# A change to a kernel

A Trainium2 kernel in Tile. Each change is traced through the code before it is run; then its result is given, and at the end why.

## The inputs

From the reference program:

~~~python
D_MODEL = 1024
BATCH = 1
SEQ = 512
DEPTH = 2
CHUNK = 64
N_META = 16
N_A_LAYERS = DEPTH // 2
N_B_LAYERS = DEPTH - N_A_LAYERS
D_RNN = 3 * D_MODEL // 2
N_LRU_BLOCKS = 16
LRU_BLOCK = D_RNN // N_LRU_BLOCKS
LRU_C = 8.0
CONV_A_WIDTH = 4
N_FOX_HEADS = 16
FOX_HEAD_DIM = D_MODEL // N_FOX_HEADS
Q_BLOCK = 128
D_FF = ((8 * D_MODEL // 3 + 255) // 256) * 256
CONV_F_WIDTH = 3
DN_ALPHA = (2 * DEPTH) ** 0.25
DN_BETA = (8 * DEPTH) ** -0.25
LN_EPS = 1e-5
kernel_name = "yoco_rglru_fox_convffn_deepnorm"
_drawn_inputs = setup_inputs
def setup_inputs(seed: int = 0) -> dict:
    key = jax.random.key(seed)
    ks = jax.random.split(key, 24)
    f32 = jnp.float32
    d = D_MODEL
    def nrm(k, shape, scale):
        return jax.random.normal(k, shape, f32) * scale
    u = jax.random.uniform(ks[9], (N_A_LAYERS, D_RNN), f32, 0.9, 0.999)
    a0 = u ** (1.0 / LRU_C)
    lam = jnp.log(a0) - jnp.log1p(-a0)
    kv_w = jnp.concatenate([
        nrm(ks[11], (d, d), d ** -0.5),
        nrm(ks[12], (d, d), d ** -0.5 * DN_BETA),
        nrm(ks[13], (d, N_FOX_HEADS), d ** -0.5),
    ], axis=1)
    return {
        "x": nrm(ks[0], (BATCH, SEQ, d), 1.0),
        "meta": nrm(ks[1], (N_META, d), 1.0),
        "a_w_in": nrm(ks[2], (N_A_LAYERS, d, 2 * D_RNN), d ** -0.5),
        "a_conv_w": nrm(ks[3], (N_A_LAYERS, CONV_A_WIDTH, D_RNN), CONV_A_WIDTH ** -0.5),
        "a_conv_b": nrm(ks[4], (N_A_LAYERS, D_RNN), 0.02),
        "a_w_r": nrm(ks[5], (N_A_LAYERS, N_LRU_BLOCKS, LRU_BLOCK, LRU_BLOCK), LRU_BLOCK ** -0.5),
        "a_b_r": nrm(ks[6], (N_A_LAYERS, D_RNN), 0.02),
        "a_w_i": nrm(ks[7], (N_A_LAYERS, N_LRU_BLOCKS, LRU_BLOCK, LRU_BLOCK), LRU_BLOCK ** -0.5),
        "a_b_i": nrm(ks[8], (N_A_LAYERS, D_RNN), 0.02),
        "a_lambda": lam,
        "a_w_out": nrm(ks[10], (N_A_LAYERS, D_RNN, d), D_RNN ** -0.5 * DN_BETA),
        "kv_w": kv_w,
        "kv_f_b": jax.random.uniform(ks[14], (N_FOX_HEADS,), f32, 1.0, 4.0),
        "b_w_in": nrm(ks[15], (N_B_LAYERS, d, 2 * d), d ** -0.5),
        "b_w_out": nrm(ks[16], (N_B_LAYERS, d, d), d ** -0.5 * DN_BETA),
        "f_w_in": nrm(ks[17], (DEPTH, d, 2 * D_FF), d ** -0.5),
        "f_conv_w": nrm(ks[18], (DEPTH, CONV_F_WIDTH, 2 * D_FF), CONV_F_WIDTH ** -0.5),
        "f_conv_b": nrm(ks[19], (DEPTH, 2 * D_FF), 0.02),
        "f_w_out": nrm(ks[20], (DEPTH, D_FF, d), D_FF ** -0.5 * DN_BETA),
        "ln1_g": 1.0 + nrm(ks[21], (DEPTH, d), 0.02),
        "ln1_b": nrm(ks[22], (DEPTH, d), 0.02),
        "ln2_g": 1.0 + nrm(ks[23], (DEPTH, d), 0.02),
        "ln2_b": nrm(jax.random.fold_in(key, 99), (DEPTH, d), 0.02),
    }
def setup_inputs(seed=0):
    import zlib
    import numpy as np
    out = dict(_drawn_inputs(seed))
    spreads = {}
    factors = {'a_b_r': 64.0,
     'a_b_i': 58.895,
     'kv_f_b': 166.704,
     'f_conv_b': 6.282,
     'kv_w': 3.006,
     'b_w_in': 4.486,
     'b_w_out': 3.584}
    for name, (base, spread) in spreads.items():
        noise = np.random.default_rng([zlib.crc32(name.encode()), seed]).standard_normal(out[name].shape)
        drawn = base * np.exp(spread * noise) if base else spread * noise
        out[name] = __import__('jax').numpy.asarray(drawn.astype(out[name].dtype))
    for name, factor in factors.items():
        out[name] = (out[name] * factor).astype(out[name].dtype)
    return out
~~~

## The kernel

This version passes the check below. Parts that the changes do not touch are left out, as marked.

~~~python
import math
from contextlib import ExitStack
import concourse.bass as bass
import concourse.tile as tile
from concourse import mybir
from concourse._compat import with_exitstack
F32 = mybir.dt.float32
F32R = mybir.dt.float32r
AF = mybir.ActivationFunctionType
ALU = mybir.AluOpType
AX = mybir.AxisListType
D, SEQ, META = 1024, 512, 16
T = SEQ + META
RNN, FF, HEADS, HD = 1536, 2816, 16, 64
KD, KR, KF = D // 128, RNN // 128, FF // 128
ALPHA = 4.0 ** 0.25
EPS = 1e-5
PAD = 4
SLOT = PAD + T
NG, NL = 45, 3
AHEAD, EARLY, URGENT = 50, 200, 200
FILL = [5] + [4] * 12 + [2, 2, 0]
LRU_NZ = [(0, 0), (1, 0), (0, 1), (1, 1), (2, 1), (1, 2), (2, 2)]
P_ACW, P_ACB, P_BR, P_BI, P_LAM = 0, 48, 60, 72, 84
P_FC = 96
P_LN = P_FC + 2 * 4 * 44
NPRM = P_LN + 2 * 4 * 8
class Slot:
    def __init__(self, ap):
        self.f, self.r = ap.bitcast(F32), ap.bitcast(F32R)
class Memory:
    def __init__(self, pool, n, name):
        self.pool, self.idle, self.count, self.name = pool, list(range(n)), 0, name
    def take(self, dtype):
        p = Place()
        p.owner, p.i = self, self.idle.pop(0)
        self.count += 1
        p.ap = self.pool.tile([128, 2 * SLOT], dtype, tag=f"{self.name}{p.i}", bufs=1, name=f"{self.name}_{self.count}")
        p.slots = [Slot(p.ap[:, :SLOT]), Slot(p.ap[:, SLOT:])]
        return p
class Place:
    def __getitem__(self, j):
        return self.slots[j]
    def free(self):
        self.owner.idle.append(self.i)
@with_exitstack
def trunk(ctx: ExitStack, tc: tile.TileContext, d, out):
    nc = tc.nc
    const = ctx.enter_context(tc.tile_pool(name="const", bufs=1))
    psum = ctx.enter_context(tc.tile_pool(name="psum", bufs=1, space=bass.MemoryType.PSUM))
    mem, loads = Memory(const, NG, "g"), Memory(const, NL, "l")
    turn = [0]
    def fresh_bank(i):
        return psum.tile([128, 512], F32, tag=f"b{i}", bufs=1, name="bank")
    def bank():
        turn[0] += 1
        return fresh_bank((turn[0] - 1) % 8)
    prm = const.tile([128, NPRM], F32, name="prm")
    cst = const.tile([128, 272], F32, name="cst")
    small = const.tile([128, 176], F32, name="small")
    ones = const.tile([128, 128], F32, name="ones")
    fb = const.tile([HEADS, 1], F32, name="fb")
    ident, tri = cst[:, 0:128], cst[:, 128:256]
    eps = small[:, 36:37]
    def col(i):
        return prm[:, i:i + 1]
    def tt(eng, o, a, b, op):
        return eng.tensor_tensor(o, a, b, op=op)
    def stt(o, a, s, b, op0, op1):
        return nc.vector.scalar_tensor_tensor(o, in0=a, scalar=s, in1=b, op0=op0, op1=op1)
    def act(o, i, f, order=None, **k):
        x = nc.scalar.activation(o, i, f, **k)
        if order:
            tc.stamp_issue_order_token(x.ins, order)
        return x
    class Weights:
        def __init__(self, ap, per=8, width=128):
            self.ap, self.per, self.width = ap, per, width
            self.live = {}
        def get(self, i):
            n = i // self.per
            if n not in self.live:
                w = self.per * self.width
                raw, hi, lo = loads.take(F32), mem.take(F32R), mem.take(F32R)
                with tc.high_priority(EARLY):
                    nc.sync.dma_start(raw.ap[:, :w], self.ap[n])
                with tc.high_priority(AHEAD):
                    nc.scalar.copy(hi.ap[:, :w], raw.ap[:, :w])
                    tt(nc.vector, lo.ap[:, :w], raw.ap[:, :w], hi.ap[:, :w].bitcast(F32), ALU.subtract)
                raw.free()
                self.live[n] = hi, lo
            hi, lo = self.live[n]
            s = slice((i % self.per) * self.width, (i % self.per + 1) * self.width)
            return hi.ap[:, s], lo.ap[:, s]
        def ahead(self, n):
            for i in range(n):
                self.get(i * self.per)
        def drop(self, upto):
            for n in sorted(self.live):
                if (n + 1) * self.per <= upto:
                    for p in self.live.pop(n):
                        p.free()
    def mm(ps, w, x, first, last):
        nc.tensor.matmul(ps, lhsT=w, rhs=x, start=first, stop=last)
    def turned(ps, x):
        nc.tensor.transpose(ps, x, ident[:x.shape[0], :x.shape[0]])
    def project(ps, W, base, xs, cols, n=None, k0=0, between={}):
        n = n or len(xs)
        for k, x in enumerate(xs, k0):
            if k in between:
                between[k]()
            wh, wl = W.get(base + k)
            xh, xl = x[0].r[:, cols], x[1].r[:, cols]
            mm(ps, wh, xh, k == 0, False)
            mm(ps, wh, xl, False, False)
            mm(ps, wl, xh, False, k == n - 1)
    def project_all(units, xs, between={}):
        n = len(xs)
        for k, x in enumerate(xs):
            if k in between:
                between[k]()
            for ps, W, base, cols in units:
                project(ps, W, base, [x], cols, n, k)
    def split(p, src, cols, rows=slice(0, 128), func=AF.Copy, **k):
        act(p[0].r[rows, cols], src, AF.Copy)
        tt(nc.vector, p[1].r[rows, cols], src, p[0].f[rows, cols], ALU.subtract)
    def split_half(p, src, cols):
        act(p[0].r[:, cols], src, AF.Copy, scale=0.5)
        stt(p[1].r[:, cols], src, 0.5, p[0].f[:, cols], ALU.mult, ALU.subtract)
    def tok(a, n):
        return slice(PAD + a, PAD + a + n)
    A = slice(PAD, SLOT)
# ... lines 133 to 152 left out
    def log1p_series(o, e, t1, t2):
        nc.vector.tensor_scalar(t1, e, 2.0, None, op0=ALU.add)
        nc.vector.reciprocal(t2, t1)
        tt(nc.vector, t1, e, t2, ALU.mult)
        tt(nc.vector, t2, t1, t1, ALU.mult)
        nc.vector.tensor_scalar(o, t2, 1.0 / 15.0, None, op0=ALU.mult)
        for n in (13, 11, 9, 7, 5, 3):
            stt(o, o, 1.0 / n, t2, ALU.add, ALU.mult)
        stt(o, o, 1.0, t1, ALU.add, ALU.mult)
        nc.vector.tensor_scalar(o, o, 2.0, None, op0=ALU.mult)
    m8, p4 = small[:, 0:12], small[:, 12:24]
    def decay_rates():
        lam = prm[:, P_LAM:P_LAM + KR]
        w0, w1, w2, w3 = (small[:, 40 + 12 * i:52 + 12 * i] for i in range(4))
        act(w0, lam, AF.Abs)
        act(w0, w0, AF.Exp, scale=-1.0)
        log1p_series(w3, w0, w1, w2)
        nc.vector.tensor_scalar(w1, lam, -1.0, 0.0, op0=ALU.mult, op1=ALU.max)
        tt(nc.vector, w1, w1, w3, ALU.add)
        nc.vector.tensor_scalar(m8, w1, -8.0, None, op0=ALU.mult)
        nc.vector.tensor_scalar(p4, w1, 4.0, None, op0=ALU.mult)
        nc.sync.dma_start(cst, d["cst"])
        nc.sync.dma_start(fb, d["fb"])
    class Norm:
        def __init__(self, old, old32, halves, layer, which, tail, keep=True, last=False):
            self.old, self.old32, self.halves, self.tail, self.keep, self.last = old, old32, halves, tail, keep, last
            self.base = P_LN + (layer * 4 + which * 2) * 8
            self.rp = None
        def r(self, m, c):
            return self.rp[m // 2][m % 2].f[:, c]
        def add(self, m, h, ps, first, final):
            t0, n = self.halves[h]
            c = tok(t0, n)
            if self.rp is None:
                self.rp = [mem.take(F32) for _ in range(KD // 2)]
            r = self.r(m, c)
            early = KD - self.tail
            if final and m >= early:
                tt(nc.vector, r, r, ps[:, :n], ALU.add)
            elif first and self.old32:
                stt(r, self.old32[m // 2][m % 2].f[:, c], ALPHA, ps[:, :n], ALU.mult, ALU.add)
            elif first:
                hi, lo = self.old[m].slots
                stt(r, lo.f[:, c], ALPHA, ps[:, :n], ALU.mult, ALU.add)
                stt(r, hi.f[:, c], ALPHA, r, ALU.mult, ALU.add)
            else:
                tt(nc.vector, r, r, ps[:, :n], ALU.add)
            if not final:
                return
            if m == 0 and h == 0:
                self.S, self.Q, self.X = mem.take(F32), mem.take(F32), [mem.take(F32), mem.take(F32)]
            S, s = self.S[0].f[:, c], self.S[1].f[:, c]
            if m == 1:
                tt(nc.gpsimd, S, self.r(0, c), r, ALU.add)
            elif 1 < m < early:
                tt(nc.vector if m == early - 1 else nc.gpsimd, S, S, r, ALU.add)
            if m >= early:
                self.square(m, h, c)
                tt(nc.vector, S, S, r, ALU.add)
        def center(self, h, first):
            t0, n = self.halves[h]
            c = tok(t0, n)
            early = KD - self.tail
            S, s = self.S[0].f[:, c], self.S[1].f[:, c]
            mean = bank()[:, :n]
            mm(mean, ones, S, True, True)
            act(s, mean, AF.Copy, scale=KD / early)
            stt(S, s, -float(early), S, ALU.mult, ALU.add)
            for k in range(early):
                tt(nc.vector, self.r(k, c), self.r(k, c), s, ALU.subtract)
                self.square(k, h, c)
            for k in range(early, KD):
                r = self.r(k, c)
                if not first:
                    tt(nc.vector, r, r, s, ALU.subtract)
                elif self.old32:
                    stt(r, self.old32[k // 2][k % 2].f[:, c], ALPHA, s, ALU.mult, ALU.subtract)
                else:
                    hi, lo = self.old[k].slots
                    stt(r, lo.f[:, c], ALPHA, s, ALU.mult, ALU.subtract)
                    stt(r, hi.f[:, c], ALPHA, r, ALU.mult, ALU.add)
            act(small[:, 38:39], self.X[h][1].f[:, c.start:c.start + 1], AF.Sqrt)
        def square(self, m, h, c):
            r, q = self.r(m, c), self.Q[0].f[:, c]
            e = nc.vector if m >= KD - self.tail else nc.gpsimd
            if m == 0:
                act(q, r, AF.Square)
            else:
                x = self.X[h][m % 2].f[:, c]
                act(x, r, AF.Square)
                tt(e, q, q, x, ALU.add)
        def places(self, h):
            n = self.halves[h][1]
            blocks = -(-n // 128)
            w = -(-n // blocks // 32) * 32
            return w, [min(i * w, n - w) for i in range(blocks)]
        def measure(self, h):
            t0 = self.halves[h][0]
            w, at = self.places(h)
            B = len(at)
            self.b = bank()
            ps = self.b[:, 496:]
            for q, src in enumerate((self.S[0], self.Q[0])):
                for i, o in enumerate(at):
                    mm(ps[:w, 4 * q + i:4 * q + i + 1], src.f[:, PAD + t0 + o:PAD + t0 + o + w], ones[:, 0:1], True, True)
            few = small[:, 144 + 16 * h:160 + 16 * h]
            sh, v = few[:w, 0:B], few[:w, 4:4 + B]
            nc.vector.tensor_copy(sh, ps[:w, 0:B])
            tt(nc.vector, v, sh, sh, ALU.mult)
            tt(nc.vector, v, ps[:w, 4:4 + B], v, ALU.subtract)
            act(v, v, AF.Sqrt, bias=eps[:w])
            nc.vector.reciprocal(v, v)
        def spread(self, h, new):
            t0, n = self.halves[h]
            c = tok(t0, n)
            w, at = self.places(h)
            few = small[:, 144 + 16 * h:160 + 16 * h]
            shift, rstd = self.b, bank()
            for o, x in ((shift, few[:w, 0:4]), (rstd, few[:w, 4:8])):
                for i, a in enumerate(at):
                    mm(o[:, a:a + w], x[:, i:i + 1].broadcast_to([w, 128]), ident[:w, :w], True, True)
            s = self.S[1].f[:, c]
            act(s, shift[:, :n], AF.Copy)
            for m in range(KD):
                r = self.r(m, c)
                if m < 3:
                    tt(nc.vector, r, r, shift[:, :n], ALU.subtract)
                else:
                    tt(nc.gpsimd, r, r, s, ALU.subtract)
            for m in range(KD):
                r = self.r(m, c)
                g, b = col(self.base + m), col(self.base + 8 + m)
                stt(r, r, g, rstd[:, :n], ALU.mult, ALU.mult)
                if self.last:
                    act(r, r, AF.Identity, bias=b)
                    nc.sync.dma_start(out[m][:, t0 - META:t0 - META + n], r)
                    continue
                p = new[m]
                act(p[0].r[:, c], r, AF.Identity, bias=b)
                stt(p[1].r[:, c], r, b, p[0].f[:, c], ALU.add, ALU.subtract)
                if self.keep:
                    nc.gpsimd.tensor_scalar(r, r, b, None, op0=ALU.add)
        def fresh(self):
            new = []
            for m in range(KD):
                p = mem.take(F32R)
                for s in p.slots:
                    nc.gpsimd.memset(s.f[:, :PAD], 0.0)
                new.append(p)
            return new
        def close(self):
            keep = self.keep
            for p in ([] if keep else self.rp) + [self.S, self.Q] + self.X:
                p.free()
            return self.rp if keep else None
    def out_unit(W, base, ins, norm, m, h, first, final, held={}, between={}):
        K = len(ins)
        t0, n = norm.halves[h]
        ps, k = held.get((m, h)) or (bank(), 0)
        project(ps[:, :n], W, base + m * K, ins[k:], tok(t0, n), K, k, between)
        norm.add(m, h, ps, first, final)
        if h == 1:
            W.drop(base + (m + 1) * K)
    def out_hold(W, base, ins, norm, m, h, n):
        t0, w = norm.halves[h]
        ps = bank()
        project(ps[:, :w], W, base + m * len(ins), ins[:n], tok(t0, w), len(ins))
        return ps, n
    def out_last(W, base, ins, norm, first, following, held={}):
        cut, K = KD - norm.tail, len(ins)
        for m in range(cut):
            for h in range(2):
                out_unit(W, base, ins, norm, m, h, first, True, held)
        norm.center(0, first)
        for m in range(cut, KD):
            with tc.high_priority(URGENT):
                out_unit(W, base, ins, norm, m, 0, first, True)
            if m == cut:
                norm.center(1, first)
        for V, n in following:
            V.ahead(n)
        new = None if norm.last else norm.fresh()
        for m in range(cut, KD):
            with tc.high_priority(0 if m == cut else URGENT):
                out_unit(W, base, ins, norm, m, 1, first, True, {}, {2 * K // 3: lambda: norm.measure(0)} if m == cut else {})
            if m == cut:
                norm.spread(0, new)
        for p in ins + ((norm.old32 or norm.old) if first else []):
            p.free()
        if norm.last:
            norm.measure(1)
            norm.spread(1, new)
        norm.new = new
        return new
    def rest(norm):
        def measure():
            with tc.high_priority(URGENT):
                norm.measure(1)
        def spread():
            with tc.high_priority(100):
                norm.spread(1, norm.new)
        return {1: measure, 3: spread}
    HALVES = [(0, 272), (272, 256)]
    NEED = [(14, 258), (272, 256)]
    used = {}
    def gbank(first, n):
        used[first] = used.get(first, -1) + 1
        return fresh_bank(first + used[first] % n)
    W_lru, W_gate = Weights(d["w_lru"], per=7), Weights(d["w_gate"])
    xc, ax = [], []
    def recurrent_in(g):
        for m in range(3 * g, 3 * g + 3):
# ... lines 365 to 367 left out
            for t0, n in HALVES:
                ps = gbank(0, 4)
                project(ps[:, :n + 4], W_rec, m * KD, xs, slice(t0, t0 + n + 4))
                c = tok(t0, n)
                act(x.f[:, c], ps[:, 4:n + 4], AF.Identity, scale=col(P_ACW + 36 + m), bias=col(P_ACB + m))
                for j in (2, 1, 0):
                    stt(x.f[:, c], ps[:, j + 1:j + 1 + n], col(P_ACW + 12 * j + m), x.f[:, c], ALU.mult, ALU.add)
                split(p, x.f[:, c], c)
            W_rec.drop((m + 1) * KD)
            xc.append(p)
            ax.append(q)
    def lru(g):
# ... lines 380 to 392 left out
        for mc in range(3):
            m = 3 * g + mc
            r = gates[mc][0].f[:, A]
            act(ax[m][0].f[:, A], r, AF.Exp, scale=m8[:, m:m + 1], order="lru")
            act(r, r, AF.Tanh, scale=p4[:, m:m + 1], order="lru")
        for mc in range(3):
            r = gates[mc][0].f[:, A]
            act(r, r, AF.Sqrt, order="lru")
        for mc in range(3):
            m = 3 * g + mc
            r, i = (s.f[:, A] for s in gates[mc].slots)
            a, x = (s.f[:, A] for s in ax[m].slots)
            stt(r, a, 1.0, r, ALU.add, ALU.mult)
            tt(nc.gpsimd, i, i, x, ALU.mult)
            tt(nc.vector, r, r, i, ALU.mult)
            nc.vector.tensor_tensor_scan(x, a, r, initial=0.0, op0=ALU.mult, op1=ALU.add)
            gates[mc].free()
            xc[m].free()
    ps_in = []
    def gate_project(m):
        q = ax[m]
        for t0, n in HALVES:
            ps = gbank(0, 4)
            c = tok(t0, n)
            project(ps[:, :n], W_gate, m * KD, xs, c)
            if m < KR - 3:
                nc.vector.tensor_copy(q[0].f[:, c], ps[:, :n])
            else:
                act(q[0].f[:, c], ps[:, :n], AF.Gelu_apprx_tanh, order="lru")
        W_gate.drop((m + 1) * KD)
    def gate_finish(m):
        q, p = ax[m], mem.take(F32R)
        if m < KR - 3:
            act(q[0].f[:, A], q[0].f[:, A], AF.Gelu_apprx_tanh, order="lru")
        tt(nc.vector, q[1].f[:, A], q[0].f[:, A], q[1].f[:, A], ALU.mult)
        split(p, q[1].f[:, A], A)
        q.free()
        ps_in.append(p)
    recurrent_in(0)
    decay_rates()
    recurrent_in(1)
    lru(0)
    recurrent_in(2)
    lru(1)
    recurrent_in(3)
    lru(2)
    for m in range(2):
        gate_project(m)
    lru(3)
    for m in range(KR):
        if m >= 2:
            gate_project(m)
        gate_finish(m)
    for p in xs:
        p.free()
    W_fin = [Weights(d[f"w_fin{i}"]) for i in range(2)]
    W_aout, norm = Weights(d["w_aout"]), Norm(None, x32, HALVES, 0, 0, 2)
    held = {(0, i): out_hold(W_aout, 0, ps_in, norm, 0, i, KR - 1) for i in range(2)}
    h = out_last(W_aout, 0, ps_in, norm, True, [(W_fin[0], 3)], held)
    def conv_ffn(layer, before, halves, norm, following):
        h, h32 = before.new, before.rp
        norm.old32 = h32
        W, V = W_fin[layer], Weights(d[f"w_fout{layer}"])
        base = P_FC + layer * 4 * 44
        cols = slice(PAD + halves[0][0], PAD + halves[1][0] + halves[1][1])
        gs, ts = [], {}
        def conv(m, v, half, ps):
            t0, n = halves[half]
            i = base + 22 * v + m
            x = ts[m][v].f[:, tok(t0, n)]
            act(x, ps[:, 2:n + 2], AF.Identity, scale=col(i + 88), bias=col(i + 132))
            stt(x, ps[:, 1:n + 1], col(i + 44), x, ALU.mult, ALU.add)
            stt(x, ps[:, 0:n], col(i), x, ALU.mult, ALU.add)
            if half == 1:
                W.drop((2 * m + v + 1) * KD)
        def part(m, v, half):
            t0, n = halves[half]
            ps = bank()
            return ps[:, :n + 2], W, (2 * m + v) * KD, slice(PAD + t0 - 2, PAD + t0 + n)
        def first_chunks():
            mv = [(m, v) for m in range(2) for v in range(2)]
            for half in range(2):
                units = [part(m, v, half) for m, v in mv]
                project_all(units, h, {} if half else rest(before))
                if half == 0:
                    for m in range(2):
                        ts[m] = mem.take(F32)
                for (m, v), u in zip(mv, units):
                    conv(m, v, half, u[0])
            before.close()
        def gated(m):
            t = ts[m]
            a, b = t[0].f[:, cols], t[1].f[:, cols]
            act(a, a, AF.Gelu_apprx_tanh)
            tt(nc.vector, b, a, b, ALU.mult)
            p = mem.take(F32R)
            split(p, b, cols)
            t.free()
            gs.append(p)
        first_chunks()
        gated(0)
        gated(1)
        half_way = KF // 2
        for m in range(2, KF):
            ts[m] = mem.take(F32)
            for v in range(2):
                for half in range(2):
                    u = part(m, v, half)
                    project(u[0], W, u[2], h, u[3])
                    conv(m, v, half, u[0])
            if m == half_way:
                for k in range(KD):
                    for half in range(2):
                        out_unit(V, 0, gs, norm, k, half, True, False)
                for p in h32 + gs:
                    p.free()
                gs = []
            gated(m)
        for p in h:
            p.free()
        held = {(0, i): out_hold(V, KD * half_way, gs, norm, 0, i, half_way - 1) for i in range(2)}
        return out_last(V, KD * half_way, gs, norm, False, following, held)
    W_f, W_g = Weights(d["w_f"], per=8, width=HEADS), Weights(d["w_g"])
    W_k, W_q = Weights(d["w_k"]), Weights(d["w_q"])
    after = Norm(None, None, HALVES, 0, 1, 2, keep=False)
    h = conv_ffn(0, norm, HALVES, after, [(W_f, 1), (W_k, 1), (W_q, 1), (W_g, 1)])
    R = slice(0, HEADS)
    za, zb, zc, cs = mem.take(F32), mem.take(F32), mem.take(F32), mem.take(F32R)
    def forget(half, ps):
        t0, n = HALVES[half]
        c = tok(t0, n)
        z, e, t1, lg, t2 = (s.f[R, c] for s in (za[0], za[1], zb[0], zb[1], zc[0]))
        act(e, ps[R, :n], AF.Abs, bias=fb)
        act(e, e, AF.Exp, scale=-1.0)
        act(z, ps[R, :n], AF.Identity, bias=fb)
        log1p_series(lg, e, t1, t2)
        stt(z, z, 0.0, lg, ALU.min, ALU.subtract)
        nc.vector.memset(t1, 1.0)
        start = za[1].f[R, c.start - 1:c.start] if half else 0.0
        nc.vector.tensor_tensor_scan(e, t1, z, initial=start, op0=ALU.mult, op1=ALU.add)
        C = [cs[0].r[32 * i:32 * i + HEADS, c] for i in range(4)]
        act(C[0], e, AF.Copy)
        tt(nc.vector, C[1], e, cs[0].f[R, c], ALU.subtract)
        act(C[2], e, AF.Copy, scale=-1.0)
        tt(nc.vector, C[3], cs[0].f[R, c], e, ALU.subtract)
        if half:
            W_f.drop(8)
            for p in (za, zb, zc):
                p.free()
    sg, sg0 = [], const.tile([128, 8, 2], F32, name="sg0")
    def gate_unit(m, half, ps=None):
        t0, n = NEED[half]
        if m % 2 == 0 and half == 0:
            sg.append(mem.take(F32))
        c = tok(t0, n)
        if ps is None:
            ps = gbank(0, 2)
            project(ps[:, :n], W_g, m * KD, h, c)
        o = sg[m // 2][m % 2].f
        act(o[:, c], ps[:, :n], AF.Tanh, scale=0.5)
        if half == 0:
            nc.gpsimd.tensor_copy(sg0[:, m, :], o[:, tok(14, 2)])
        else:
            W_g.drop((m + 1) * KD)
    W_v = Weights(d["w_v"], per=4, width=256)
    VT = [(0, 16)] + [(16 + 128 * i, 128) for i in range(4)]
    V = {}
    def value_unit(quarter, ti):
        ch, c0 = quarter // 2, quarter % 2 * 256
        t0, n = VT[ti]
        ps = gbank(0, 2)[:n, :256]
        c = tok(t0, n)
        for k, x in enumerate(h):
            wh, wl = W_v.get(quarter * KD + k)
            xh, xl = x[0].r[:, c], x[1].r[:, c]
            mm(ps, xh, wh, k == 0, False)
            mm(ps, xl, wh, False, False)
            mm(ps, xh, wl, False, k == KD - 1)
# ... lines 571 to 584 left out
    QB, KB = [[mem.take(F32R) for _ in range(2)] for _ in range(2)]
    PM, MP = mem.take(F32R), mem.take(F32R)
    top, bottom = own = [slice(0, 64), slice(64, 128)]
    for p in QB + KB:
        for hp, s in enumerate(p.slots):
# ... lines 590 to 597 left out
    def pair_unit(j, which, half, ps=None):
# ... lines 599 to 602 left out
        t0, n = (NEED if which else HALVES)[half]
        W = W_q if which else W_k
# ... lines 605 to 620 left out
        for hp in range(2):
# ... lines 622 to 627 left out
    def bias_rows(j):
        for hp in range(2):
            r, o = 2 * j + hp, 64 - 64 * hp
            nc.sync.dma_start(QB[j % 2][hp].f[o + 2:o + 4, :T], cs[0].f[r:r + 33:32, A])
            nc.sync.dma_start(KB[j % 2][hp].f[o:o + 2, :T], cs[0].f[64 + r:97 + r:32, A])
    m0 = const.tile([2, HEADS, META], F32, name="m0")
    st0 = const.tile([2, 3, HEADS], F32, name="st0")
    heads = {}
    def scores(i):
        j, hp = i // 2, i % 2
        ka, qa, kb, qb = pairs[j][0], pairs[j][1], KB[j % 2], QB[j % 2]
        XY = mem.take(F32)
        Z = heads[i - 1][2] if hp else mem.take(F32)
        X, Y, Z0 = XY[0], XY[1], Z[hp]
        P = [None, X.f[:, 0:144], X.f[:, 144:416], Y.f[:, 0:400], Z0.f[:, 0:528]]
        heads[i] = (P, XY, Z)
        bk = [gbank(2, 3) for _ in range(3)]
        place = {(4, 0): (bk[0], 0), (4, 1): (bk[1], 0), (3, 0): (bk[2], 0), (2, 0): (bk[0], 240), (1, 0): (bk[1], 288), (0, 0): (bk[2], 400)}
        st = small[:, 96 + 24 * hp:96 + 24 * hp + 24]
        for ti, (t0, n) in ((4, VT[4]), (3, VT[3]), (2, VT[2]), (1, VT[1]), (0, (14, 2))):
            nk = t0 + n
            parts = [(0, nk)] if nk <= 512 else [(0, 240), (240, 288)]
            q1, q2 = qa[hp].r[:, t0:t0 + n], qb[hp].r[rows[hp], t0:t0 + n]
            sc = []
            for x, (k0, kn) in enumerate(parts):
                pb, c0 = place[ti, x]
                ps = pb[:n, c0:c0 + kn]
                ks = slice(k0, k0 + kn)
                mm(ps, q1, ka[hp].r[:, ks], True, False)
                mm(ps, q2, kb[hp].r[rows[hp], ks], False, True)
                if ti and k0 + kn == nk:
                    dg = ps[:, kn - n:kn]
                    tt(nc.vector, dg, dg, tri[:n, :n], ALU.add)
                sc.append((ps, ks))
            if ti == 0:
                act(m0[:, i, :], sc[0][0], AF.Copy)
                break
            mx, sm, rc = st[:n, ti:ti + 1], st[:n, 8 + ti:9 + ti], st[:n, 16 + ti:17 + ti]
            mx2, sm2 = st[:n, 5:6], st[:n, 13:14]
            nc.vector.tensor_reduce(mx, sc[0][0], axis=AX.X, op=ALU.max, negate=True)
            if len(sc) > 1:
                nc.vector.tensor_reduce(mx2, sc[1][0], axis=AX.X, op=ALU.max, negate=True)
                tt(nc.vector, mx, mx, mx2, ALU.min)
            act(P[ti][:, sc[0][1]], sc[0][0], AF.Exp, bias=mx, accum_out=sm)
            if len(sc) > 1:
                act(P[ti][:, sc[1][1]], sc[1][0], AF.Exp, bias=mx, accum_out=sm2)
                tt(nc.vector, sm, sm, sm2, ALU.add)
            nc.vector.reciprocal(rc, sm)
            (nc.vector if ti < 2 else nc.gpsimd).tensor_scalar(P[ti], P[ti], rc, None, op0=ALU.mult)
            if ti > 2:
                yield
        if hp:
            pairs[j][0].free()
            pairs[j][1].free()
        yield
    def weigh_early(i):
        P = heads[i][0]
        E1, E2 = mem.take(F32R), mem.take(F32R)
        E3 = heads[i - 1][5] if i % 2 else mem.take(F32R)
        heads[i] += (E1, E2, E3)
        b1 = gbank(5, 3)
        for ti in range(1, 5):
            turned(b1[:, (ti - 1) * 128:ti * 128], P[ti][:, 16:144])
        split(E1, b1, slice(0, 512))
        b2 = gbank(5, 3)
        for ti in range(2, 5):
            turned(b2[:, (ti - 2) * 128:(ti - 1) * 128], P[ti][:, 144:272])
        turned(b2[:, 384:512], P[4][:, 400:528])
        split(E2, b2, slice(0, 512))
    def weigh_meta(i):
        P, pm = heads[i][0], PM[i % 2]
        bm = gbank(5, 3)
        for ti in range(1, 5):
            turned(bm[0:16, (ti - 1) * 128:ti * 128], P[ti][:, 0:16])
        act(pm.r[0:16, 0:512], bm[0:16, :], AF.Copy)
        act(pm.r[64:80, 0:512], bm[0:16, :], AF.Copy)
        tt(nc.vector, pm.r[32:48, 0:512], bm[0:16, :], pm.f[0:16, 0:512], ALU.subtract)
    def weigh_late(i):
        P, E3 = heads[i][0], heads[i][5][i % 2]
        b3 = gbank(5, 3)
        for ti in range(3, 5):
            turned(b3[:, (ti - 3) * 128:(ti - 2) * 128], P[ti][:, 272:400])
        act(E3.r[:, 0:256], b3[:, :256], AF.Copy)
        tt(nc.vector, E3.r[:, 256:512], b3[:, :256], E3.f[:, 0:256], ALU.subtract)
        heads[i][1].free()
        if i % 2:
            heads[i][2].free()
    og = []
    def mix(i):
        j, hp = i // 2, i % 2
        P, XY, Z, E1, E2, E3 = heads[i]
        e3 = E3[hp].r
        ch = j // 4
        vc = slice((j % 4) * 128, (j % 4) * 128 + 128)
        o = gbank(5, 3)
        for ti, ph, pl in ((1, E1[0].r[:, 0:512], E1[1].r[:, 0:512]), (2, E2[0].r[:, 0:384], E2[1].r[:, 0:384]),
                           (4, E2[0].r[:, 384:512], E2[1].r[:, 384:512]), (3, e3[:, 0:256], e3[:, 256:512])):
            vh, vl = (s.r[:, vc] for s in V[ti, ch].slots)
            ot = o[:, (ti - 1) * 128:]
            mm(ot[:, :ph.shape[1]], vh, ph, ti == 1, False)
            mm(ot[:, :ph.shape[1]], vh, pl, False, False)
            mm(ot[:, :ph.shape[1]], vl, ph, False, False)
        mm(o, V[0, ch][0].r[0:80, vc], PM[hp].r[0:80, 0:512], False, True)
        s_out = sg[j // 2][j % 2].f
        x = s_out[own[hp], PAD + META:]
        stt(x, x, 1.0, o[own[hp], :], ALU.add, ALU.mult)
        E1.free()
        E2.free()
        if hp:
            E3.free()
            p = mem.take(F32R)
            split_half(p, s_out[:, PAD + META:], slice(PAD + META, SLOT))
            og.append(p)
            if j % 2:
                sg[j // 2].free()
            if j % 4 == 3:
                for ti in range(1, 5):
                    V[ti, ch].free()
    def meta_softmax():
        hb = [2, HEADS, META]
        tt(nc.vector, m0, m0, cst[0:2, 256:272].unsqueeze(1).broadcast_to(hb), ALU.add)
        nc.vector.tensor_reduce(st0[:, 0], m0, axis=AX.X, op=ALU.max)
        tt(nc.vector, m0, m0, st0[:, 0].unsqueeze(2).broadcast_to(hb), ALU.subtract)
        act(m0, m0, AF.Exp)
        nc.vector.tensor_reduce(st0[:, 1], m0, axis=AX.X, op=ALU.add)
        nc.vector.reciprocal(st0[:, 2], st0[:, 1])
        tt(nc.vector, m0, m0, st0[:, 2].unsqueeze(2).broadcast_to(hb), ALU.mult)
    def meta_weigh():
        ps = gbank(5, 3)
        for i in range(HEADS):
            turned(ps[0:16, 2 * i:2 * i + 2], m0[:, i, :])
        pm = MP[0]
        act(pm.r[0:16, 0:32], ps[0:16, 0:32], AF.Copy)
        act(pm.r[64:80, 0:32], ps[0:16, 0:32], AF.Copy)
        tt(nc.vector, pm.r[32:48, 0:32], ps[0:16, 0:32], pm.f[0:16, 0:32], ALU.subtract)
    def meta_mix():
        ps = gbank(5, 3)
        for i in range(HEADS):
            j = i // 2
            mm(ps[:, 2 * i:2 * i + 2], V[0, j // 4][0].r[0:80, (j % 4) * 128:(j % 4) * 128 + 128], MP[0].r[0:80, 2 * i:2 * i + 2], True, True)
        for hp in range(2):
            o = ps[own[hp], 0:32].rearrange("p (j x q) -> p j x q", x=2, q=2)[:, :, hp, :]
            stt(sg0[own[hp]], sg0[own[hp]], 1.0, o, ALU.add, ALU.mult)
        MP.free()
    def meta_rows(j):
        split_half(og[j], sg0[:, j, :], tok(14, 2))
    first = [(W_f, R), (W_k, slice(0, 128)), (W_q, slice(0, 128)), (W_g, slice(0, 128))]
    for half in range(2):
        banks = [bank() for _ in first]
        units = []
        for (W, r), ps in zip(first, banks):
            t0, n = (HALVES if W in (W_f, W_k) else NEED)[half]
            units.append((ps[r, :n], W, 0, tok(t0, n)))
        project_all(units, h, {} if half else rest(after))
        forget(half, banks[0])
        pair_unit(0, 0, half, banks[1])
        pair_unit(0, 1, half, banks[2])
        gate_unit(0, half, banks[3])
    after.close()
    bias_rows(0)
    for ti in range(5):
        value_unit(0, ti)
    step = scores(0)
    def unit(f, *a):
        return lambda: f(*a)
    pair_units = lambda j: [lambda: (bias_rows(j), pair_unit(j, 0, 0))] + [unit(pair_unit, j, w, x) for w, x in ((0, 1), (1, 0), (1, 1))]
    gate_units = lambda m: [unit(gate_unit, m, x) for x in range(2)]
    value_units = lambda q: [unit(value_unit, q, ti) for ti in range(5)]
    todo = gate_units(1) + pair_units(1) + pair_units(2) + value_units(1) + gate_units(2) + pair_units(3) + gate_units(3)
    todo += pair_units(4) + value_units(2) + gate_units(4) + pair_units(5) + gate_units(5) + pair_units(6) + value_units(3)
    todo += pair_units(7) + gate_units(6) + gate_units(7)
    W_bout, norm, held = Weights(d["w_bout"]), Norm(h, None, NEED, 1, 0, 3), {}
    def hold(m, i, n):
        t0, w = NEED[1]
        held[m, 1] = ps, k = gbank(i, n), len(og)
        project(ps[:, :w], W_bout, m * KD, og, tok(t0, w), KD)
    todo += [unit(hold, 0, 0, 2), unit(hold, 1, 0, 2)]
    for f in todo[:2]:
        next(step)
        f()
    next(step)
    todo = todo[2:]
    for i in range(HEADS):
        n = FILL[i]
        now, todo = todo[:n], todo[n:]
        step = scores(i + 1) if i < HEADS - 1 else iter(range(3))
        x = max(1, n - 3)
        parts = [now[:x], now[x:x + 1], now[x + 1:x + 2], now[x + 2:]]
        if i == HEADS - 1:
            parts = [[unit(hold, 2, 2, 3), meta_weigh], [unit(hold, 3, 2, 3)], [meta_mix, unit(hold, 4, 2, 3)], []]
        weigh_early(i)
        for f in parts[0]:
            f()
        next(step)
        weigh_meta(i)
        for f in parts[1]:
            f()
        next(step)
        weigh_late(i)
        for f in parts[2]:
            f()
        if i == HEADS - 1:
            for j in range(7):
                meta_rows(j)
        next(step)
        if i == HEADS - 2:
            meta_softmax()
        for f in parts[3]:
            f()
        mix(i)
    assert not todo
    meta_rows(7)
    turn[0] = 5
    for p in [cs, PM, V[0, 0], V[0, 1]] + QB + KB:
        p.free()
    out_last(W_bout, 0, og, norm, True, [(W_fin[1], 3)], held)
    LAST = [(16, 256), (272, 256)]
    conv_ffn(1, norm, LAST, Norm(None, None, LAST, 1, 1, 2, keep=False, last=True), [])
def _tiles(w, order=None):
    k, m = w.shape
    return w.reshape(k // 128, 128, m // 128, 128).transpose(2, 0, 1, 3)
def _pack(t, per=8):
    n, p, c = t.shape
    return t.reshape(n // per, per, p, c).transpose(0, 2, 1, 3).reshape(n // per, p, per * c)
def _cols(v):
    return v.reshape(-1, 128).T
def _layout(i):
    import numpy as np
    a = {}
    x = np.concatenate([i["meta"], i["x"][0]], axis=0).T
    a["x"] = x.reshape(KD, 128, T)
    win = i["a_w_in"][0]
    a["w_gate"] = _pack(_tiles(win[:, :RNN]).reshape(-1, 128, 128))
    a["w_rec"] = _pack(_tiles(win[:, RNN:]).reshape(-1, 128, 128))
    lru = np.zeros((4, 2, 7, 128, 128), np.float32)
    for g in range(4):
        for t, name in enumerate(("a_w_r", "a_w_i")):
            full = np.zeros((384, 384), np.float32)
            for b in range(4):
                full[96 * b:96 * b + 96, 96 * b:96 * b + 96] = i[name][0, 4 * g + b]
            for j, (kc, mc) in enumerate(LRU_NZ):
                lru[g, t, j] = full[128 * kc:128 * kc + 128, 128 * mc:128 * mc + 128]
    a["w_lru"] = _pack(lru.reshape(56, 128, 128), 7)
    a["w_aout"] = _pack(_tiles(i["a_w_out"][0]).reshape(-1, 128, 128))
    for l in range(2):
        t = _tiles(i["f_w_in"][l])
        t = np.stack([t[:KF], t[KF:]], axis=1)
        a[f"w_fin{l}"] = _pack(t.reshape(-1, 128, 128))
        t = _tiles(i["f_w_out"][l])
        t = np.concatenate([t[:, :KF // 2].reshape(-1, 128, 128), t[:, KF // 2:].reshape(-1, 128, 128)], axis=0)
        a[f"w_fout{l}"] = _pack(t)
    kv = i["kv_w"]
    a["w_k"] = _pack(_tiles(kv[:, :D]).reshape(-1, 128, 128))
    v = kv[:, D:2 * D].reshape(KD, 128, 4, 256).transpose(2, 0, 1, 3)
    a["w_v"] = _pack(v.reshape(-1, 128, 256), 4)
    a["w_f"] = _pack(kv[:, 2 * D:].reshape(KD, 128, HEADS))
    a["w_q"] = _pack(_tiles(i["b_w_in"][0][:, :D]).reshape(-1, 128, 128))
    a["w_g"] = _pack(_tiles(i["b_w_in"][0][:, D:]).reshape(-1, 128, 128))
    a["w_bout"] = _pack(_tiles(i["b_w_out"][0]).reshape(-1, 128, 128))
    cols = [_cols(i["a_conv_w"][0, j]) for j in range(4)]
    cols += [_cols(i[n][0]) for n in ("a_conv_b", "a_b_r", "a_b_i", "a_lambda")]
    for l in range(2):
        cols += [_cols(i["f_conv_w"][l, j]) for j in range(3)] + [_cols(i["f_conv_b"][l])]
    for l in range(2):
        cols += [_cols(i[n][l]) for n in ("ln1_g", "ln1_b", "ln2_g", "ln2_b")]
    a["prm"] = np.concatenate(cols, axis=1)
    a["fb"] = i["kv_f_b"].reshape(HEADS, 1)
    tri = np.where(np.arange(128)[None, :] <= np.arange(128)[:, None], 0.0, -1e30)
    tri0 = np.where(np.arange(META)[None, :] <= np.arange(128)[:, None] + META - 2, 0.0, -1e30)
    a["cst"] = np.concatenate([np.eye(128), tri, tri0], axis=1).astype(np.float32)
    return {k: np.ascontiguousarray(v) for k, v in a.items()}
def kernel(**inputs):
    import numpy as _np
    import concourse.bacc as _bacc
    from concourse.bass_utils import run_bass_kernel_spmd as _run
    arrays = _layout({k: _np.asarray(v) for k, v in inputs.items()})
    nc = _bacc.Bacc("TRN2", target_bir_lowering=False, num_devices=1)
    aps = {k: nc.dram_tensor(k + "_d", v.shape, mybir.dt.from_np(v.dtype), kind="ExternalInput").ap() for k, v in arrays.items()}
    out = nc.dram_tensor("out_d", (KD, 128, SEQ), F32, kind="ExternalOutput").ap()
# ... lines 907 to 910 left out
    got = _np.asarray(r.results[0]["out_d"])
    return _np.ascontiguousarray(got.reshape(D, SEQ).T).reshape(1, SEQ, D)
~~~

## The check

Each version is built for the chip and then run in the instruction-level simulator with its race detector on. The run must end, and the outputs must be finite and agree with the reference within bounds. A version can fail by a data race, a semaphore race, a deadlock, NaN or inf, wrong values, a read of memory that it has not written, or a refusal by the build. The simulator fills memory that was never written with NaN and refuses most reads of bytes that still belong to an earlier tile. Tile gives a tile its slot at its first write; tiles of one tag take their slots in the order in which the code first writes them, while other ready work may be reordered; a deadlock over slots is found when the kernel is built.

## Change 1, to the kernel above

~~~diff
--- before.py
+++ after.py
@@ -19,7 +19,7 @@
 SLOT = PAD + T
 NG, NL = 45, 3
 AHEAD, EARLY, URGENT = 50, 200, 200
-FILL = [5] + [4] * 12 + [2, 2, 0]
+FILL = [4] * HEADS
 LRU_NZ = [(0, 0), (1, 0), (0, 1), (1, 1), (2, 1), (1, 2), (2, 2)]
 P_ACW, P_ACB, P_BR, P_BI, P_LAM = 0, 48, 60, 72, 84
 P_FC = 96
@@ -49,10 +49,12 @@
     const = ctx.enter_context(tc.tile_pool(name="const", bufs=1))
     psum = ctx.enter_context(tc.tile_pool(name="psum", bufs=1, space=bass.MemoryType.PSUM))
     mem, loads = Memory(const, NG, "g"), Memory(const, NL, "l")
-    turn = [0]
+    turn, reserved = [0], set()
     def fresh_bank(i):
         return psum.tile([128, 512], F32, tag=f"b{i}", bufs=1, name="bank")
     def bank():
+        while turn[0] % 8 in reserved:
+            turn[0] += 1
         turn[0] += 1
         return fresh_bank((turn[0] - 1) % 8)
     prm = const.tile([128, NPRM], F32, name="prm")
@@ -308,25 +310,32 @@
     def out_unit(W, base, ins, norm, m, h, first, final, held={}, between={}):
         K = len(ins)
         t0, n = norm.halves[h]
-        ps, k = held.get((m, h)) or (bank(), 0)
+        if (m, h) in held:
+            ps, k, b = held[m, h]
+            reserved.remove(b)
+        else:
+            ps, k = bank(), 0
         project(ps[:, :n], W, base + m * K, ins[k:], tok(t0, n), K, k, between)
         norm.add(m, h, ps, first, final)
         if h == 1:
             W.drop(base + (m + 1) * K)
-    def out_hold(W, base, ins, norm, m, h, n):
+    def out_hold(W, base, ins, K, norm, m, h):
         t0, w = norm.halves[h]
         ps = bank()
-        project(ps[:, :w], W, base + m * len(ins), ins[:n], tok(t0, w), len(ins))
-        return ps, n
-    def out_last(W, base, ins, norm, first, following, held={}):
-        cut, K = KD - norm.tail, len(ins)
+        reserved.add((turn[0] - 1) % 8)
+        project(ps[:, :w], W, base + m * K, ins, tok(t0, w), K)
+        return ps, len(ins), (turn[0] - 1) % 8
+    def out_last(W, base, ins, norm, first, following, held={}, tail=None):
+        cut = KD - norm.tail
         for m in range(cut):
             for h in range(2):
-                out_unit(W, base, ins, norm, m, h, first, True, held)
+                out_unit(W, base, ins, norm, m, h, first and not tail, True, held)
         norm.center(0, first)
+        W, base, ins = tail or (W, base, ins)
+        K = len(ins)
         for m in range(cut, KD):
             with tc.high_priority(URGENT):
-                out_unit(W, base, ins, norm, m, 0, first, True)
+                out_unit(W, base, ins, norm, m, 0, first, True, held)
             if m == cut:
                 norm.center(1, first)
         for V, n in following:
@@ -447,7 +456,7 @@
         p.free()
     W_fin = [Weights(d[f"w_fin{i}"]) for i in range(2)]
     W_aout, norm = Weights(d["w_aout"]), Norm(None, x32, HALVES, 0, 0, 2)
-    held = {(0, i): out_hold(W_aout, 0, ps_in, norm, 0, i, KR - 1) for i in range(2)}
+    held = {(0, i): out_hold(W_aout, 0, ps_in[:-1], KR, norm, 0, i) for i in range(2)}
     h = out_last(W_aout, 0, ps_in, norm, True, [(W_fin[0], 3)], held)
     def conv_ffn(layer, before, halves, norm, following):
         h, h32 = before.new, before.rp
@@ -510,7 +519,7 @@
             gated(m)
         for p in h:
             p.free()
-        held = {(0, i): out_hold(V, KD * half_way, gs, norm, 0, i, half_way - 1) for i in range(2)}
+        held = {(0, i): out_hold(V, KD * half_way, gs[:-1], half_way, norm, 0, i) for i in range(2)}
         return out_last(V, KD * half_way, gs, norm, False, following, held)
     W_f, W_g = Weights(d["w_f"], per=8, width=HEADS), Weights(d["w_g"])
     W_k, W_q = Weights(d["w_k"]), Weights(d["w_q"])
@@ -743,32 +752,36 @@
             if j % 4 == 3:
                 for ti in range(1, 5):
                     V[ti, ch].free()
-    def meta_softmax():
-        hb = [2, HEADS, META]
-        tt(nc.vector, m0, m0, cst[0:2, 256:272].unsqueeze(1).broadcast_to(hb), ALU.add)
-        nc.vector.tensor_reduce(st0[:, 0], m0, axis=AX.X, op=ALU.max)
-        tt(nc.vector, m0, m0, st0[:, 0].unsqueeze(2).broadcast_to(hb), ALU.subtract)
-        act(m0, m0, AF.Exp)
-        nc.vector.tensor_reduce(st0[:, 1], m0, axis=AX.X, op=ALU.add)
-        nc.vector.reciprocal(st0[:, 2], st0[:, 1])
-        tt(nc.vector, m0, m0, st0[:, 2].unsqueeze(2).broadcast_to(hb), ALU.mult)
-    def meta_weigh():
+    def meta_softmax(heads):
+        n = len(heads)
+        hb = [2, n, META]
+        x = m0[:, heads[0]:heads[0] + n, :]
+        a, b, c = (st0[:, i, heads[0]:heads[0] + n] for i in range(3))
+        tt(nc.vector, x, x, cst[0:2, 256:272].unsqueeze(1).broadcast_to(hb), ALU.add)
+        nc.vector.tensor_reduce(a, x, axis=AX.X, op=ALU.max)
+        tt(nc.vector, x, x, a.unsqueeze(2).broadcast_to(hb), ALU.subtract)
+        act(x, x, AF.Exp)
+        nc.vector.tensor_reduce(b, x, axis=AX.X, op=ALU.add)
+        nc.vector.reciprocal(c, b)
+        tt(nc.vector, x, x, c.unsqueeze(2).broadcast_to(hb), ALU.mult)
+    def meta_weigh(heads):
         ps = gbank(5, 3)
-        for i in range(HEADS):
+        for i in heads:
             turned(ps[0:16, 2 * i:2 * i + 2], m0[:, i, :])
-        pm = MP[0]
-        act(pm.r[0:16, 0:32], ps[0:16, 0:32], AF.Copy)
-        act(pm.r[64:80, 0:32], ps[0:16, 0:32], AF.Copy)
-        tt(nc.vector, pm.r[32:48, 0:32], ps[0:16, 0:32], pm.f[0:16, 0:32], ALU.subtract)
-    def meta_mix():
+        pm, c = MP[0], slice(2 * heads[0], 2 * heads[-1] + 2)
+        act(pm.r[0:16, c], ps[0:16, c], AF.Copy)
+        act(pm.r[64:80, c], ps[0:16, c], AF.Copy)
+        tt(nc.vector, pm.r[32:48, c], ps[0:16, c], pm.f[0:16, c], ALU.subtract)
+    def meta_mix(heads):
         ps = gbank(5, 3)
-        for i in range(HEADS):
+        for i in heads:
             j = i // 2
             mm(ps[:, 2 * i:2 * i + 2], V[0, j // 4][0].r[0:80, (j % 4) * 128:(j % 4) * 128 + 128], MP[0].r[0:80, 2 * i:2 * i + 2], True, True)
+        js = slice(heads[0] // 2, heads[-1] // 2 + 1)
         for hp in range(2):
-            o = ps[own[hp], 0:32].rearrange("p (j x q) -> p j x q", x=2, q=2)[:, :, hp, :]
-            stt(sg0[own[hp]], sg0[own[hp]], 1.0, o, ALU.add, ALU.mult)
-        MP.free()
+            o = ps[own[hp], 0:32].rearrange("p (j x q) -> p j x q", x=2, q=2)[:, js, hp, :]
+            x = sg0[own[hp], js]
+            stt(x, x, 1.0, o, ALU.add, ALU.mult)
     def meta_rows(j):
         split_half(og[j], sg0[:, j, :], tok(14, 2))
     first = [(W_f, R), (W_k, slice(0, 128)), (W_q, slice(0, 128)), (W_g, slice(0, 128))]
@@ -796,51 +809,57 @@
     todo = gate_units(1) + pair_units(1) + pair_units(2) + value_units(1) + gate_units(2) + pair_units(3) + gate_units(3)
     todo += pair_units(4) + value_units(2) + gate_units(4) + pair_units(5) + gate_units(5) + pair_units(6) + value_units(3)
     todo += pair_units(7) + gate_units(6) + gate_units(7)
-    W_bout, norm, held = Weights(d["w_bout"]), Norm(h, None, NEED, 1, 0, 3), {}
-    def hold(m, i, n):
-        t0, w = NEED[1]
-        held[m, 1] = ps, k = gbank(i, n), len(og)
-        project(ps[:, :w], W_bout, m * KD, og, tok(t0, w), KD)
-    todo += [unit(hold, 0, 0, 2), unit(hold, 1, 0, 2)]
-    for f in todo[:2]:
-        next(step)
+    W_bout, norm, held = [Weights(d[f"w_bout{i}"], per) for i, per in enumerate((6, 5, 8))], Norm(h, None, NEED, 1, 0, 3), {}
+    def early_unit(m, half):
+        out_unit(W_bout[0], 0, og[:6], norm, m, half, True, False)
+    def hold(m):
+        held[m, 0] = out_hold(W_bout[2], -5 * KD, og[:6], KD, norm, m, 0)
+    todo += [unit(early_unit, m, half) for m in range(5) for half in range(2)]
+    for f in todo[:3]:
+        next(step, None)
         f()
-    next(step)
-    todo = todo[2:]
+    todo = todo[3:]
+    batches = range(0, 12), range(12, 16)
     for i in range(HEADS):
         n = FILL[i]
         now, todo = todo[:n], todo[n:]
         step = scores(i + 1) if i < HEADS - 1 else iter(range(3))
         x = max(1, n - 3)
         parts = [now[:x], now[x:x + 1], now[x + 1:x + 2], now[x + 2:]]
-        if i == HEADS - 1:
-            parts = [[unit(hold, 2, 2, 3), meta_weigh], [unit(hold, 3, 2, 3)], [meta_mix, unit(hold, 4, 2, 3)], []]
+        batch = batches[i == HEADS - 1] if i in (11, HEADS - 1) else None
+        if i == 12:
+            for j in range(6):
+                meta_rows(j)
         weigh_early(i)
         for f in parts[0]:
             f()
         next(step)
         weigh_meta(i)
+        if batch:
+            meta_weigh(batch)
         for f in parts[1]:
             f()
         next(step)
         weigh_late(i)
+        if batch:
+            meta_mix(batch)
         for f in parts[2]:
             f()
-        if i == HEADS - 1:
-            for j in range(7):
-                meta_rows(j)
         next(step)
-        if i == HEADS - 2:
-            meta_softmax()
+        if i in (10, HEADS - 2):
+            meta_softmax(batches[i > 10])
         for f in parts[3]:
             f()
+        if i == HEADS - 1:
+            hold(5)
         mix(i)
     assert not todo
+    hold(6)
+    meta_rows(6)
     meta_rows(7)
-    turn[0] = 5
-    for p in [cs, PM, V[0, 0], V[0, 1]] + QB + KB:
+    for p in [cs, PM, MP, V[0, 0], V[0, 1]] + QB + KB:
         p.free()
-    out_last(W_bout, 0, og, norm, True, [(W_fin[1], 3)], held)
+    out_last(W_bout[1], 0, og[6:], norm, True, [(W_fin[1], 3)], held, (W_bout[2], -5 * KD, og))
     LAST = [(16, 256), (272, 256)]
     conv_ffn(1, norm, LAST, Norm(None, None, LAST, 1, 1, 2, keep=False, last=True), [])
 def _tiles(w, order=None):
@@ -883,7 +902,10 @@
     a["w_f"] = _pack(kv[:, 2 * D:].reshape(KD, 128, HEADS))
     a["w_q"] = _pack(_tiles(i["b_w_in"][0][:, :D]).reshape(-1, 128, 128))
     a["w_g"] = _pack(_tiles(i["b_w_in"][0][:, D:]).reshape(-1, 128, 128))
-    a["w_bout"] = _pack(_tiles(i["b_w_out"][0]).reshape(-1, 128, 128))
+    t = _tiles(i["b_w_out"][0])
+    a["w_bout0"] = _pack(t[:5, :6].reshape(-1, 128, 128), 6)
+    a["w_bout1"] = _pack(t[:5, 6:].reshape(-1, 128, 128), 5)
+    a["w_bout2"] = _pack(t[5:].reshape(-1, 128, 128))
     cols = [_cols(i["a_conv_w"][0, j]) for j in range(4)]
     cols += [_cols(i[n][0]) for n in ("a_conv_b", "a_b_r", "a_b_i", "a_lambda")]
     for l in range(2):
~~~

### Trace

1. The diff, hunk by hunk.
 - `FILL` becomes 4 for each of 16 heads.
 - `bank()` skips the indices in `reserved`.
 - `out_unit`, `out_hold` and `out_last` carry the bank index, and `tail` swaps weights and inputs at `cut`.
 - Both existing `out_hold` calls pass `[:-1]` and K.
 - `meta_softmax`, `meta_weigh` and `meta_mix` take a range of heads; MP is freed at the end.
 - The head loop gains `early_unit` (5 x 2), `hold(5)`, two meta batches and earlier `meta_rows`; `hold(6)` comes after the loop; `turn[0] = 5` goes.
 - `w_bout` is split into three arrays packed 6, 5 and 8.

2. Does `assert not todo` hold?
 - The list up to `gate_units(7)` is 23 + 26 + 8 = 57, and 10 early units make 67. The prelude takes 3 and FILL takes 64.
 - The old version had used 7 items after i=0 (2 + 5); now 3 + 4 = 7, so i=1..12 run the same units.
 - The old code drained `scores(0)` with three `next` calls, and so does the new prelude. Unit 7, `bias_rows(2)`, overwrites QB[0]/KB[0]; it sits in `parts[3]` of i=0, after the third step of `scores(1)`. Closed.

3. Are the early inputs ready?
 - Items 55 and 56 are gate 7, in i=13. Early (0,0) and (0,1) are `parts[2]` and `parts[3]` of i=13; (1,0) to (2,1) fill i=14 and (3,0) to (4,1) fill i=15.
 - They read `og[:6]`; `og[5]` is appended by `mix(11)`.
 - Half 0 starts at token 14. Columns 14 and 15 come from `meta_rows(0..5)` at the start of i=12, after `meta_mix(range(0, 12))` in i=11.

4. Is each meta batch complete?
 - Head 11 writes `m0` in the third step of i=10, just before softmax over 0..11. Head 15 does so in i=14, before softmax over 12..15.
 - Batch 0 reads `sg0` for m=0..5. Gate 5 is items 38 and 39, run by i=9. Value quarter 2, items 27 to 31, serves heads 8..11.
 - PSUM columns written are 0:24 or 24:32, and `c` reads the same ones. `js` is 0:6 or 6:8, so each `sg0` pair is updated once.
 - Reductions give [2,n] from [2,n,16] on the free axis, and each operation has at most one PSUM tensor input. MP's untouched rows were initialised in left-out lines; nothing here widens the rows read.

5. Weight indices.
 - Array 0: tiles m*6+k, five chunks, and `drop((m+1)*6)` releases chunk m.
 - Array 1: ten tiles in two chunks; m=2 reads tiles 4 and 5 across the chunks, and `drop(6)` releases chunk 0 only afterwards.
 - Array 2: base -40 + 5*8 = 0, then 8 and 16.
 - `hold(5)` accumulates k=0..5 with n=8 and no stop; `out_last` resumes with `ins[6:]`, k0=6 and stops at k=7.

6. Residual arithmetic.
 - Early m<5 use `first=True, final=False`, writing r = ALPHA*old + partial. `out_last` then uses `first and not tail`, False, and adds the two remaining blocks once.
 - m>=5 get r from `center(h, True)` before their products are added. K is recomputed after the swap. No value is counted twice.

7. Do the 45 places suffice?
 - In i=13, after `weigh_late`: h 8, sg 1, cs/PM/MP 3, QB/KB 4, V 6, pair 7 2, XY14 and Z 2, E 3, og 6: 35. The four `rp` places and one weight pair give 41.
 - The start of i=14 is 37; three E give 40, a weight pair 42, XY15 43. The end of i=14 is 36, and i=15 peaks at 40.
 - In `out_last`: h 8, rp 4, og 8, S/Q/X 4, weights 6, following 6, new 8: 44. It fits by one.

8. Which banks does the running `bank()` give, with no reset?
 - From printed calls: first hold and projection end at 20 (2+10+4+4). The FFN's first chunks bring 30, its loop 110, half-way products 126, holds 128, `out_last` 146. The first attention units with `rest` bring 156.
 - Left-out `lru` and `pair_unit` lines could shift this; printed siblings use `gbank`.
 - Index 156 mod 8 is 4, so early banks run 4,5,6,7,0,1,2,3,4,5.

9. Can early (0,0) on bank 4 deadlock with `scores(14)`?
 - `gbank(2, 3)` is called three times per head, so `bk[2]` is bank 4. It is written at ti=3 in step two and at ti=0 in step three; early (0,0) is coded between.
 - Its new tile must wait for `bk[2]` to be released. The remaining accesses are the ti=0 matmuls and the copy into `m0`; they need qa, ka, kb and qb and the already placed tile, and nothing from early (0,0).
 - That work is ready and may be scheduled ahead, after which the bank frees. The order costs time and forms no cycle. In i=14 the units between steps use banks 7 and 0, outside 2..4.

10. Does a held bank meet `gbank`, which ignores `reserved`?
 - After ten early units the turn is 166, so `hold(5)` takes bank 6. Its release needs `og[7]`, made by `mix(15)`; a `mix(15)` on bank 6 would be a true cycle.
 - Calls of `gbank(5, 3)` before it: 15 heads x 5 = 75, plus 2 for batch 0, plus 6 in i=15: 83. Index 83 mod 3 is 2, bank 7.
 - `hold(6)` takes bank 7 after `mix(15)` is coded, and no later `gbank` runs. On the printed counts the cycle does not form.

11. Does anything overwrite the held partial sums?
 - The Trainium skill's PSUM page says a `first_mm` clears the bits over a whole bank in the quadrants written.
 - `out_last` starts at 168: banks 0..5, skip 6 and 7, then 0..3. Center takes 4, m=5 releases 6, center(1) takes 5, m=6 releases 7. Each index leaves `reserved` as its group is finished.
 - Earlier holds are consumed before any other `bank()` call, so nothing is skipped there.

12. Weighing. The riskiest access is `hold(5)` across `mix(15)`, closed by banks 6 and 7 differing; next is early (0,0) on bank 4, closed by the independence of ti=0. Unseen bank calls could move the phase, leaving a deadlock as the main alternative. The forecast is a pass.

Verdict before the run: it passes the check (chance of passing: 80 in 100).

### Result

The version deadlocked.

~~~text
DeadlockException: Deadlock detected!
Tile g_579_11844 (needed by I-11845, InstMemset from kernel.py::302) is waiting for a slot of tag 'g32' of pool 'const' (bufs=1); all of that tag's slots are held by g_370_7517.
Tile g_581_11850 (needed by I-11851, InstMemset from kernel.py::302) is waiting for a slot of tag 'g33' of pool 'const' (bufs=1); all of that tag's slots are held by g_372_7519.
Tile g_577_11838 (needed by I-11839, InstMemset from kernel.py::302) is waiting for a slot of tag 'g14' of pool 'const' (bufs=1); all of that tag's slots are held by g_463_9511.
Tile l_148_11492 (needed by I-11495, InstDMACopy from kernel.py::88) is waiting for a slot of tag 'l0' of pool 'const' (bufs=1); all of that tag's slots are held by l_145_11228.
Tile g_545_11229 (needed by I-11232, InstTensorCopy from kernel.py::90) is waiting for a slot of tag 'g16' of pool 'const' (bufs=1); all of that tag's slots are held by g_535_11125.
Tile l_149_11540 (needed by I-11543, InstDMACopy from kernel.py::88) is waiting for a slot of tag 'l1' of pool 'const' (bufs=1); all of that tag's slots are held by l_146_11313.
Tile l_150_11583 (needed by I-11586, InstDMACopy from kernel.py::88) is waiting for a slot of tag 'l2' of pool 'const' (bufs=1); all of that tag's slots are held by l_147_11416.
Tile g_548_11314 (needed by I-11317, InstTensorCopy from kernel.py::90) is waiting for a slot of tag 'g7' of pool 'const' (bufs=1); all of that tag's slots are held by g_530_11011.
Tile bank_11123 (needed by I-11130, InstMatmult from kernel.py::106) is waiting for a slot of tag 'b4' of pool 'psum' (bufs=1); all of that tag's slots are held by bank_11063.
Tile g_552_11417 (needed by I-11420, InstTensorCopy from kernel.py::90) is waiting for a slot of tag 'g35' of pool 'const' (bufs=1); all of that tag's slots are held by g_533_11059.
If the tiles on a line above must be live at the same time, raise bufs= for their tag or give some of them another tag.
[cut]
~~~

## Trying a fix

Step 9 named this wait and dismissed it. `bank_11123`, opened by early (0,0), wants b4; `bank_11063` is `bk[2]` of `scores(14)`, unfinished until ti=0, coded later. The expected reordering did not rescue it. The repair must keep early units off banks 2 to 4; banks 0 and 1 are idle.

~~~diff
--- before.py
+++ after.py
@@ -812,4 +812,5 @@
     W_bout, norm, held = [Weights(d[f"w_bout{i}"], per) for i, per in enumerate((6, 5, 8))], Norm(h, None, NEED, 1, 0, 3), {}
     def early_unit(m, half):
+        turn[0] = half
         out_unit(W_bout[0], 0, og[:6], norm, m, half, True, False)
     def hold(m):
~~~

Early units now alternate between banks 0 and 1, whose last tiles are finished by gate 7 in code order. The turn then stands at 2, so `hold(5)` and `hold(6)` take banks 2 and 3 after `scores(15)` has ended; `out_last` starts at 4 and skips both. The new risk is the changed phase in `out_last`, where center takes 0 and 1. A fault hidden behind the deadlock, in values or places, is the larger doubt. Chance of passing: 79 in 100.

The patched version passed the check.

The pass confirms the bank clash and shows no second fault in the check; the patched version was not run on a chip. The patch cures it, giving up the eight-bank rotation: from `m=1` on, each early unit waits for the previous same-half unit's add. "must keep early units off banks 2 to 4" is too wide: at the last head `iter(range(3))` issues no scores, so those units could use them.

## Why change 1 failed

With `bufs=1`, a tile's first write waits until the previous tile of its tag has been released by its last use. Where that last use is coded after the new first write, the build may never reach it. The rule combines the slot rule of the check with the code order around `next(step)`. Before the change, the `todo` units whose bank calls are printed drew on `gbank(0, 2)`, and in the printed attention code only the scores used `gbank(2, 3)` until the last head. The bank call of `pair_unit` is left out.

On a chip. The build stops while the instructions are being ordered, so no program exists and nothing reaches a chip.

On a chip. The build stops while the instructions are being ordered, so no program exists and nothing reaches a chip.

The trace in hindsight. Step 9 went wrong. It found the exact pair, then closed it with "That work is ready and may be scheduled ahead". It was taken for granted that the ti=0 matmuls would pass an earlier-coded matmul waiting for their bank; they did not.

The order was visible: `parts[2]` runs before the third `next(step)`, while `(0, 0): (bk[2], 400)` keeps the tile alive. `gbank(2, 3)` had served holds only at the last head, when `iter(range(3))` issued no scores.

The bank phase in step 8 was right: the message confirms b4 for the first early unit. Step 10's hold on bank 6 is not what stopped the build; in the patched version the holds sit on banks 2 and 3. Step 12 inherits the false closure and blames unseen `bank()` calls for the remaining deadlock risk, though the printed ones suffice.

To carry over. When units interleaved with a generator move to a rotating bank counter, list for each inserted unit the banks whose tiles still have accesses coded after it. Where those tiles hold every slot of their tag, as with `bufs=1`, treat a new tile on that tag as a possible deadlock unless something guarantees that the later accesses overtake it.
